# Scores of the second differential attention issued per head with both query tiles together, constant loads moved to another DMA queue, and small warm-up and output-queue adjustments

A Trainium2 kernel in Tile, reviewed for correctness before it was run.

## The reference

~~~python
import jax, jax.numpy as jnp
from jax import lax
import numpy as np
import math
D_MODEL = 2048
BATCH = 1
SEQ = 256
DEPTH = 1
CHUNK = 64
HG_HEADS = 8
HG_DK = 128
HG_DV = 128
HG_WIDTH = HG_HEADS * HG_DV
AT_HEADS = 16
AT_DH = 64
AT_WIDTH = AT_HEADS * AT_DH
LEFT_CHUNKS = 8
BAND = (LEFT_CHUNKS + 1) * CHUNK
REL_CLIP = 256
N_REL = 2 * REL_CLIP + 1
D_FF = 4 * D_MODEL
N_BRANCH = 2
EPS = 1e-6
D_IN = 4 * HG_WIDTH + 3 * AT_WIDTH + N_BRANCH * D_MODEL
SPLIT_POINTS = (HG_WIDTH, 2 * HG_WIDTH, 3 * HG_WIDTH, 4 * HG_WIDTH,
                4 * HG_WIDTH + AT_WIDTH, 4 * HG_WIDTH + 2 * AT_WIDTH, 4 * HG_WIDTH + 3 * AT_WIDTH)
def rms_norm(x, w):
    xf = x.astype(jnp.float32)
    y = xf * lax.rsqrt(jnp.mean(xf * xf, axis=-1, keepdims=True) + EPS)
    return (y * w.astype(jnp.float32)).astype(x.dtype)
def hgrn2_scan(q, k, v, log_g):
    B, H, T, DK = q.shape
    DV = v.shape[-1]
    nc = T // CHUNK
    def to_chunks(a):
        return a.reshape(B, H, nc, CHUNK, a.shape[-1]).transpose(2, 0, 1, 3, 4)
    causal = jnp.tril(jnp.ones((CHUNK, CHUNK), dtype=bool))
    def step(S, inp):
        qc, kc, vc, gc = inp
        b = jnp.cumsum(gc, axis=2)
        o_inter = jnp.einsum('bhtk,bhkv->bhtv', qc * jnp.exp(b), S)
        diff = b[:, :, :, None, :] - b[:, :, None, :, :]
        decay = jnp.exp(jnp.where(causal[:, :, None], diff, -jnp.inf))
        scores = jnp.einsum('bhtk,bhtsk,bhsk->bhts', qc, decay, kc)
        o_intra = jnp.einsum('bhts,bhsv->bhtv', scores, vc)
        b_last = b[:, :, -1:, :]
        S_new = jnp.exp(b_last[:, :, 0, :])[..., None] * S + jnp.einsum(
            'bhsk,bhsv->bhkv', kc * jnp.exp(b_last - b), vc)
        return S_new, o_inter + o_intra
    S0 = jnp.zeros((B, H, DK, DV), jnp.float32)
    _, o = lax.scan(step, S0, (to_chunks(q), to_chunks(k), to_chunks(v), to_chunks(log_g)))
    return o.transpose(1, 2, 0, 3, 4).reshape(B, H, T, DV)
def chunk_band_attention(q, k, v, rel_bias):
    B, H, T, Dh = q.shape
    nc = T // CHUNK
    pad = LEFT_CHUNKS * CHUNK
    kp = jnp.pad(k, ((0, 0), (0, 0), (pad, 0), (0, 0)))
    vp = jnp.pad(v, ((0, 0), (0, 0), (pad, 0), (0, 0)))
    idx = (jnp.arange(nc) * CHUNK)[:, None] + jnp.arange(BAND)[None, :]
    kb = kp[:, :, idx, :]
    vb = vp[:, :, idx, :]
    qc = q.reshape(B, H, nc, CHUNK, Dh)
    valid = idx >= pad
    t = jnp.arange(CHUNK)
    j = jnp.arange(BAND)
    rel = t[:, None] + pad - j[None, :]
    rel_idx = jnp.clip(rel, -REL_CLIP, REL_CLIP) + REL_CLIP
    bias = rel_bias[:, rel_idx].astype(jnp.float32)
    s = jnp.einsum('bhnqd,bhnkd->bhnqk', qc, kb).astype(jnp.float32) * (Dh ** -0.5) + bias[:, None]
    s = jnp.where(valid[:, None, :], s, -jnp.inf)
    p = jax.nn.softmax(s, axis=-1).astype(v.dtype)
    o = jnp.einsum('bhnqk,bhnkd->bhnqd', p, vb)
    return o.reshape(B, H, T, Dh)
def mixer_block(u, w_in, lb, hg_norm_w, rel_bias, w_branch_a, w_branch_b, w_out):
    B, T, _ = u.shape
    z = u @ w_in
    hq, hf, hi, hg, aq, ak, av, gates = jnp.split(z, SPLIT_POINTS, axis=-1)
    def to_heads(a, h):
        return a.reshape(B, T, h, -1).transpose(0, 2, 1, 3)
    f = jax.nn.sigmoid(hf.astype(jnp.float32))
    g = lb + (1.0 - lb) * f
    log_g = jnp.log(g)
    kk = 1.0 - g
    q = jax.nn.silu(hq.astype(jnp.float32)) * (HG_DK ** -0.5)
    o = hgrn2_scan(to_heads(q, HG_HEADS), to_heads(kk, HG_HEADS),
                   to_heads(hi.astype(jnp.float32), HG_HEADS), to_heads(log_g, HG_HEADS))
    o = o.transpose(0, 2, 1, 3)
    o = rms_norm(o, hg_norm_w) * jax.nn.silu(hg.reshape(B, T, HG_HEADS, HG_DV).astype(jnp.float32))
    y_a = o.reshape(B, T, HG_WIDTH).astype(u.dtype)
    ya = chunk_band_attention(to_heads(aq, AT_HEADS), to_heads(ak, AT_HEADS),
                              to_heads(av, AT_HEADS), rel_bias)
    y_b = ya.transpose(0, 2, 1, 3).reshape(B, T, AT_WIDTH)
    gate_a, gate_b = jnp.split(jax.nn.sigmoid(gates), 2, axis=-1)
    merged = gate_a * (y_a @ w_branch_a) + gate_b * (y_b @ w_branch_b)
    return merged @ w_out
def first_inputs(seed: int = 0) -> dict:
    key = jax.random.key(seed)
    ks = jax.random.split(key, 13)
    f32 = jnp.float32
    x = jax.random.normal(ks[0], (BATCH, SEQ, D_MODEL), f32)
    w_in = jax.random.normal(ks[1], (DEPTH, D_MODEL, D_IN), f32) * D_MODEL ** -0.5
    lb_logits = jax.random.normal(ks[2], (DEPTH + 1, HG_WIDTH), f32)
    hg_norm_w = 1.0 + 0.02 * jax.random.normal(ks[3], (DEPTH, HG_DV), f32)
    rel_bias = 0.1 * jax.random.normal(ks[4], (DEPTH, AT_HEADS, N_REL), f32)
    w_branch_a = jax.random.normal(ks[5], (DEPTH, HG_WIDTH, D_MODEL), f32) * HG_WIDTH ** -0.5
    w_branch_b = jax.random.normal(ks[6], (DEPTH, AT_WIDTH, D_MODEL), f32) * AT_WIDTH ** -0.5
    w_out = jax.random.normal(ks[7], (DEPTH, D_MODEL, D_MODEL), f32) * D_MODEL ** -0.5
    norm_mix_w = 1.0 + 0.02 * jax.random.normal(ks[8], (DEPTH, D_MODEL), f32)
    norm_mlp_w = 1.0 + 0.02 * jax.random.normal(ks[9], (DEPTH, D_MODEL), f32)
    w_up = jax.random.normal(ks[10], (DEPTH, D_MODEL, D_FF), f32) * D_MODEL ** -0.5
    w_down = jax.random.normal(ks[11], (DEPTH, D_FF, D_MODEL), f32) * D_FF ** -0.5
    norm_final_w = 1.0 + 0.02 * jax.random.normal(ks[12], (D_MODEL,), f32)
    return {"x": x, "w_in": w_in, "lb_logits": lb_logits, "hg_norm_w": hg_norm_w,
            "rel_bias": rel_bias, "w_branch_a": w_branch_a, "w_branch_b": w_branch_b,
            "w_out": w_out, "norm_mix_w": norm_mix_w, "norm_mlp_w": norm_mlp_w,
            "w_up": w_up, "w_down": w_down, "norm_final_w": norm_final_w}
def first_block(x, w_in, lb_logits, hg_norm_w, rel_bias, w_branch_a, w_branch_b, w_out,
              norm_mix_w, norm_mlp_w, w_up, w_down, norm_final_w):
    lb_all = jnp.cumsum(jax.nn.softmax(lb_logits.astype(jnp.float32), axis=0), axis=0)
    h = x
    for l in range(DEPTH):
        h = h + mixer_block(rms_norm(h, norm_mix_w[l]), w_in[l], lb_all[l], hg_norm_w[l],
                            rel_bias[l], w_branch_a[l], w_branch_b[l], w_out[l])
        u = rms_norm(h, norm_mlp_w[l])
        h = h + jnp.square(jax.nn.relu(u @ w_up[l])) @ w_down[l]
    return rms_norm(h, norm_final_w)
N_META = 16
GRID_W = 64
Q_BLOCK = 128
HEAD_DIM = 128
MIX_WIDTH = D_MODEL
A_WIDTH = MIX_WIDTH // 2
A_HEADS = A_WIDTH // HEAD_DIM
A_KV_HEADS = 2
A_GROUP = A_HEADS // A_KV_HEADS
B_WIDTH = MIX_WIDTH - A_WIDTH
B_V_DIM = HEAD_DIM
B_QK_DIM = HEAD_DIM // 2
B_HEADS = B_WIDTH // B_V_DIM
ROPE_THETA = 10000.0
NORM_EPS = 1e-6
A_Q_COLS = A_HEADS * HEAD_DIM
A_KV_COLS = A_KV_HEADS * HEAD_DIM
A_GATE_COLS = A_WIDTH
B_QK_COLS = B_HEADS * 2 * B_QK_DIM
B_V_COLS = B_HEADS * B_V_DIM
B_GATE_COLS = B_WIDTH
IN_PROJ_SIZES = (A_Q_COLS, A_KV_COLS, A_KV_COLS, A_GATE_COLS,
                 B_QK_COLS, B_QK_COLS, B_V_COLS, B_GATE_COLS)
IN_PROJ_WIDTH = sum(IN_PROJ_SIZES)
SPLIT_POINTS_2 = tuple(int(c) for c in np.cumsum(IN_PROJ_SIZES)[:-1])
def rmsnorm(x, g):
    xf = x.astype(jnp.float32)
    r = lax.rsqrt(jnp.mean(xf * xf, axis=-1, keepdims=True) + NORM_EPS)
    return (xf * r * g.astype(jnp.float32)).astype(x.dtype)
def alibi_slopes(n_heads):
    return 2.0 ** (-8.0 * (jnp.arange(n_heads, dtype=jnp.float32) + 1.0) / n_heads)
def axial_angles(grid_pos):
    axis_dim = HEAD_DIM // 2
    inv_freq = ROPE_THETA ** (-jnp.arange(0, axis_dim, 2, dtype=jnp.float32) / axis_dim)
    return grid_pos.astype(jnp.float32)[:, None] * inv_freq[None, :]
def rope_half(x, ang):
    x1, x2 = jnp.split(x, 2, axis=-1)
    c, s = jnp.cos(ang), jnp.sin(ang)
    return jnp.concatenate([x1 * c - x2 * s, x2 * c + x1 * s], axis=-1)
def axial_rope(x, ang_row, ang_col):
    xf = x.astype(jnp.float32)
    xr, xc = jnp.split(xf, 2, axis=-1)
    return jnp.concatenate([rope_half(xr, ang_row), rope_half(xc, ang_col)], axis=-1).astype(x.dtype)
def sweep_query_blocks(attend, qs, qpos):
    meta_out = attend(tuple(q[..., :N_META, :] for q in qs), qpos[:N_META])
    n_real = qpos.shape[0] - N_META
    n_blk = n_real // Q_BLOCK
    def to_blocks(a):
        a = a[..., N_META:, :]
        a = a.reshape(a.shape[:-2] + (n_blk, Q_BLOCK, a.shape[-1]))
        return jnp.moveaxis(a, -3, 0)
    blk_q = tuple(to_blocks(q) for q in qs)
    blk_pos = qpos[N_META:].reshape(n_blk, Q_BLOCK)
    out = lax.map(lambda args: attend(args[0], args[1]), (blk_q, blk_pos))
    out = jnp.moveaxis(out, 0, -3)
    out = out.reshape(out.shape[:-3] + (n_real, out.shape[-1]))
    return jnp.concatenate([meta_out, out], axis=-2)
def heads_first(t, n_heads, d):
    b, l, _ = t.shape
    return t.reshape(b, l, n_heads, d).transpose(0, 2, 1, 3)
def gqa_axial_mixer(qa, ka, va, q_g, k_g, ang_row, ang_col, pos):
    b, l, _ = qa.shape
    q = axial_rope(rmsnorm(heads_first(qa, A_HEADS, HEAD_DIM), q_g), ang_row, ang_col)
    k = axial_rope(rmsnorm(heads_first(ka, A_KV_HEADS, HEAD_DIM), k_g), ang_row, ang_col)
    v = heads_first(va, A_KV_HEADS, HEAD_DIM)
    q = q.reshape(b, A_KV_HEADS, A_GROUP, l, HEAD_DIM)
    scale = 1.0 / math.sqrt(HEAD_DIM)
    def attend(qs, qpos):
        s = jnp.einsum('bkgqd,bksd->bkgqs', qs[0], k).astype(jnp.float32) * scale
        p = jax.nn.softmax(s, axis=-1)
        return jnp.einsum('bkgqs,bksd->bkgqd', p.astype(v.dtype), v)
    o = sweep_query_blocks(attend, (q,), pos)
    return o.transpose(0, 3, 1, 2, 4).reshape(b, l, A_WIDTH)
def diff_attn_mixer(qb, kb, vb, lq1, lk1, lq2, lk2, sub_g, lambda_init, pos):
    b, l, _ = qb.shape
    q = qb.reshape(b, l, B_HEADS, 2, B_QK_DIM).transpose(0, 2, 3, 1, 4)
    k = kb.reshape(b, l, B_HEADS, 2, B_QK_DIM).transpose(0, 2, 3, 1, 4)
    q1, q2 = q[:, :, 0], q[:, :, 1]
    k1, k2 = k[:, :, 0], k[:, :, 1]
    v = heads_first(vb, B_HEADS, B_V_DIM)
    lam = (jnp.exp(jnp.sum(lq1.astype(jnp.float32) * lk1.astype(jnp.float32)))
           - jnp.exp(jnp.sum(lq2.astype(jnp.float32) * lk2.astype(jnp.float32)))
           + lambda_init)
    slopes = alibi_slopes(B_HEADS)
    kpos = pos.astype(jnp.float32)
    scale = 1.0 / math.sqrt(B_QK_DIM)
    def attend(qs, qpos):
        dist = jnp.abs(qpos.astype(jnp.float32)[:, None] - kpos[None, :])
        bias = -slopes[:, None, None] * dist[None]
        s1 = jnp.einsum('bhqd,bhkd->bhqk', qs[0], k1).astype(jnp.float32) * scale + bias
        s2 = jnp.einsum('bhqd,bhkd->bhqk', qs[1], k2).astype(jnp.float32) * scale + bias
        a = jax.nn.softmax(s1, axis=-1) - lam * jax.nn.softmax(s2, axis=-1)
        return jnp.einsum('bhqk,bhkd->bhqd', a.astype(v.dtype), v)
    o = sweep_query_blocks(attend, (q1, q2), pos)
    o = rmsnorm(o, sub_g) * (1.0 - lambda_init)
    return o.transpose(0, 2, 1, 3).reshape(b, l, B_WIDTH)
def second_inputs(seed: int = 0) -> dict:
    key = jax.random.key(seed)
    ks = jax.random.split(key, 13)
    f32 = jnp.float32
    return {
        "x": jax.random.normal(ks[0], (BATCH, SEQ, D_MODEL), f32),
        "meta_tokens": jax.random.normal(ks[1], (N_META, D_MODEL), f32),
        "pre_norm_g": 1.0 + 0.02 * jax.random.normal(ks[2], (DEPTH, D_MODEL), f32),
        "w_in": jax.random.normal(ks[3], (DEPTH, D_MODEL, IN_PROJ_WIDTH), f32) * D_MODEL ** -0.5,
        "q_norm_g": 1.0 + 0.02 * jax.random.normal(ks[4], (DEPTH, HEAD_DIM), f32),
        "k_norm_g": 1.0 + 0.02 * jax.random.normal(ks[5], (DEPTH, HEAD_DIM), f32),
        "lambda_q1": 0.1 * jax.random.normal(ks[6], (DEPTH, B_QK_DIM), f32),
        "lambda_k1": 0.1 * jax.random.normal(ks[7], (DEPTH, B_QK_DIM), f32),
        "lambda_q2": 0.1 * jax.random.normal(ks[8], (DEPTH, B_QK_DIM), f32),
        "lambda_k2": 0.1 * jax.random.normal(ks[9], (DEPTH, B_QK_DIM), f32),
        "subln_g": 1.0 + 0.02 * jax.random.normal(ks[10], (DEPTH, B_V_DIM), f32),
        "w_out": jax.random.normal(ks[11], (DEPTH, MIX_WIDTH, D_MODEL), f32) * MIX_WIDTH ** -0.5,
        "post_norm_g": 1.0 + 0.02 * jax.random.normal(ks[12], (DEPTH, D_MODEL), f32),
    }
def second_block(x, meta_tokens, pre_norm_g, w_in, q_norm_g, k_norm_g, lambda_q1, lambda_k1,
              lambda_q2, lambda_k2, subln_g, w_out, post_norm_g):
    b, n_real, _ = x.shape
    meta = jnp.broadcast_to(meta_tokens.astype(x.dtype)[None], (b, N_META, D_MODEL))
    h = jnp.concatenate([meta, x], axis=1)
    seq_len = N_META + n_real
    pos = jnp.arange(seq_len, dtype=jnp.int32)
    rows = n_real // GRID_W
    grid_row = jnp.concatenate([jnp.zeros((N_META,), jnp.int32),
                                jnp.repeat(jnp.arange(rows, dtype=jnp.int32), GRID_W)])
    grid_col = jnp.concatenate([jnp.zeros((N_META,), jnp.int32),
                                jnp.tile(jnp.arange(GRID_W, dtype=jnp.int32), rows)])
    ang_row = axial_angles(grid_row)
    ang_col = axial_angles(grid_col)
    for layer in range(DEPTH):
        lambda_init = 0.8 - 0.6 * math.exp(-0.3 * layer)
        hn = rmsnorm(h, pre_norm_g[layer])
        proj = jnp.einsum('bld,dc->blc', hn, w_in[layer])
        qa, ka, va, ga, qb, kb, vb, gb = jnp.split(proj, SPLIT_POINTS_2, axis=-1)
        ya = gqa_axial_mixer(qa, ka, va, q_norm_g[layer], k_norm_g[layer],
                             ang_row, ang_col, pos) * jax.nn.silu(ga)
        yb = diff_attn_mixer(qb, kb, vb, lambda_q1[layer], lambda_k1[layer], lambda_q2[layer],
                             lambda_k2[layer], subln_g[layer], lambda_init, pos) * jax.nn.silu(gb)
        y = jnp.einsum('blc,cd->bld', jnp.concatenate([ya, yb], axis=-1), w_out[layer])
        h = h + rmsnorm(y, post_norm_g[layer])
    return h[:, N_META:, :]
def setup_inputs(seed=0):
    out = dict(first_inputs(seed))
    for name, value in second_inputs(seed + 1).items():
        if name != "x":
            out[name + "_2"] = value
    return out
def reference(
    x, w_in, lb_logits, hg_norm_w, rel_bias, w_branch_a, w_branch_b, w_out, norm_mix_w,
    norm_mlp_w, w_up, w_down, norm_final_w, meta_tokens_2, pre_norm_g_2, w_in_2, q_norm_g_2,
    k_norm_g_2, lambda_q1_2, lambda_k1_2, lambda_q2_2, lambda_k2_2, subln_g_2, w_out_2,
    post_norm_g_2,
):
    x = first_block(
        x, w_in, lb_logits, hg_norm_w, rel_bias, w_branch_a, w_branch_b, w_out, norm_mix_w,
        norm_mlp_w, w_up, w_down, norm_final_w,
    )
    return second_block(
        x, meta_tokens_2, pre_norm_g_2, w_in_2, q_norm_g_2, k_norm_g_2, lambda_q1_2,
        lambda_k1_2, lambda_q2_2, lambda_k2_2, subln_g_2, w_out_2, post_norm_g_2,
    )
_drawn_inputs = setup_inputs
def setup_inputs(seed=0):
    import zlib
    import numpy as np
    out = dict(_drawn_inputs(seed))
    spreads = {}
    factors = {'hg_norm_w': 6.973,
     'rel_bias': 6.157,
     'norm_mix_w': 4.584,
     'norm_mlp_w': 2.704,
     'q_norm_g_2': 8.0,
     'k_norm_g_2': 8.0,
     'lambda_q1_2': 3.106,
     'subln_g_2': 4.403,
     'post_norm_g_2': 3.845}
    for name, (base, spread) in spreads.items():
        noise = np.random.default_rng([zlib.crc32(name.encode()), seed]).standard_normal(out[name].shape)
        drawn = base * np.exp(spread * noise) if base else spread * noise
        out[name] = __import__('jax').numpy.asarray(drawn.astype(out[name].dtype))
    for name, factor in factors.items():
        out[name] = (out[name] * factor).astype(out[name].dtype)
    return out
~~~

## The kernel before

This version passed the check below.

Parts that the change does not touch are left out, as marked.

~~~python
from collections import deque
from contextlib import ExitStack
import concourse.bass as bass
import concourse.tile as tile
from concourse import mybir
from concourse._compat import with_exitstack
F32 = mybir.dt.float32
F32R = mybir.dt.float32r
U8 = mybir.dt.uint8
AF = mybir.ActivationFunctionType
ALU = mybir.AluOpType
AX = mybir.AxisListType
P = 128
D = 2048
NCH = 512
EPS = 1e-6
META = 16
NKEY = 256 + META
HI_AHEAD, LO_AHEAD, N_HI, N_LO = 3, 2, 4, 3
C_LB, C_MIX, C_MLP, C_PRE, C_HG, C_SUB = 0, 16, 32, 48, 64, 65
@with_exitstack
def two_blocks_kernel(
# ... lines 23 to 47 left out
):
    nc = tc.nc
    raw_p = ctx.enter_context(tc.tile_pool(name="raw", bufs=3))
    wh_p = ctx.enter_context(tc.tile_pool(name="whp", bufs=N_HI))
    wl_p = ctx.enter_context(tc.tile_pool(name="wlp", bufs=N_LO))
    op_p = ctx.enter_context(tc.tile_pool(name="op", bufs=8))
    res_p = ctx.enter_context(tc.tile_pool(name="res", bufs=4))
    c4_p = ctx.enter_context(tc.tile_pool(name="c4", bufs=10))
    w2_p = ctx.enter_context(tc.tile_pool(name="w2", bufs=10))
    sm_p = ctx.enter_context(tc.tile_pool(name="sm", bufs=16))
    cst = ctx.enter_context(tc.tile_pool(name="cst", bufs=1))
    acc_p = ctx.enter_context(tc.tile_pool(name="acc", bufs=4, space=bass.MemoryType.PSUM))
    sp_p = ctx.enter_context(tc.tile_pool(name="sp", bufs=4, space=bass.MemoryType.PSUM))
# ... lines 61 to 64 left out
    def c4(shape):
        return c4_p.tile(shape, F32, tag="c4", name=nm("c4_"))
    def w2(shape):
        return w2_p.tile(shape, F32, tag="w2", name=nm("w2_"))
    def sm(shape):
        return sm_p.tile(shape, F32, tag="sm", name=nm("sm_"))
    def ps(shape):
        return sp_p.tile(shape, F32, tag="sp", name=nm("sp_"))
# ... lines 73 to 76 left out
    ident = cst.tile([P, P], F32, name="ident")
    colt = cst.tile([P, 66], F32, name="colt")
    masks = cst.tile([P, 5, P], U8, name="masks")
    mhalf = cst.tile([P, 8], F32, name="mhalf")
    junk = cst.tile([P, NCH], mybir.dt.bfloat16, name="junk")
    lbt = cst.tile([P, 3, 8], F32, name="lbt")
    rstat = cst.tile([P, 24], F32, name="rstat")
# ... lines 84 to 90 left out
    def op_tile(name, g):
        t = op_p.tile([P, 2, 4, NKEY], F32R, tag="op", name=nm(f"op_{name}{g}_"))
        return t
    def split(dst, k0, n, src, scale=None):
        if scale is None or not isinstance(scale, (list, tuple)):
            hi, lo = dst[:, 0, k0:k0 + n, 0:256], dst[:, 1, k0:k0 + n, 0:256]
# ... lines 97 to 107 left out
    def xpose_split(src, name, g, colscale=None, one=None):
        dst = op_tile(name, g)
        if name == "z":
            mt = mt_t[0][:, 4 * g:4 * g + 4, :]
            act(out=dst[:, 0, :, 256:NKEY], in_=mt, func=AF.Copy)
            tt_(out=dst[:, 1, :, 256:NKEY], in0=mt, in1=dst[:, 0, :, 256:NKEY].bitcast(F32), op=ALU.subtract)
        for half in range(2):
            p = ps([P, 2, 256])
            for k in range(2):
                for t in range(2):
                    c = (half * 2 + k) * P
                    nc.tensor.transpose(p[:, k, t * P:(t + 1) * P], src[:, t, c:c + P], ident_)
            if colscale is not None:
                sc = [colt[:, colscale + 4 * g + 2 * half + k:colscale + 4 * g + 2 * half + k + 1] for k in range(2)]
            else:
                sc = one
            split(dst, 2 * half, 2, p, sc)
# ... lines 125 to 141 left out
    def gap(mid):
        if not mid:
            advance(post)
        if not mid or fast[0]:
            advance(bg)
    def require(key):
# ... lines 148 to 171 left out
    class Job:
        def __init__(self, w, r0, c0, name, groups, evac, keys=False):
            self.w, self.r0, self.c0, self.name = w, r0, c0, name
            self.groups = list(range(groups)) if isinstance(groups, int) else groups
            self.evac, self.keys = evac, keys
            self.nk, self.nc = (8, 256) if keys else (4, NCH)
        def pieces(self):
            if self.keys:
# ... lines 180 to 182 left out
    def run_stream():
# ... lines 184 to 186 left out
        def issue(pi, between=None):
# ... lines 188 to 190 left out
            t = raw_p.tile([P, j.nk, j.nc], F32, tag="raw", name=nm("raw"))
# ... lines 192 to 194 left out
            elif pi == 1:
                cuts = (0, 2, 4)
            else:
                cuts = (0, j.nk)
            for a, b in zip(cuts, cuts[1:]):
                nc.sync.dma_start(out=t[:, a:b, :], in_=src[:, a:b, :])
                if between is not None:
                    between(b)
# ... lines 203 to 208 left out
        def prep_hi(i):
# ... lines 210 to 212 left out
            wh = wh_p.tile([P, j.nk // 2, j.nc], F32R, tag="wh", name=nm("wh"))
            for k in ((0, 1), (1, 2)) if i < 2 else ((0, j.nk // 2),):
                if i < 8:
                    first_hi(i, *k)
                k = slice(*k)
                act(out=wh[:, k], in_=t[:, k], func=AF.Copy)
            whl[i] = [wh, None]
        def prep_lo(i):
# ... lines 221 to 225 left out
            wl = whl[i][1] = wl_p.tile([P, j.nk // 2, j.nc], F32R, tag="wl", name=nm("wl"))
            for k in ((0, 1), (1, 2)) if i < 2 else ((0, j.nk // 2),):
                if i < 8:
                    first_lo(i, *k)
# ... lines 230 to 236 left out
        def multiply(i, acc, t, kk):
# ... lines 238 to 241 left out
            sl = slice(t * P, (t + 1) * P)
            for n, (a, b) in enumerate(((0, wh), (1, wh), (0, wl)) if i < 2 else ((0, wh), (0, wl), (1, wh))):
                st = g == j.groups[0] and kk == 0 and n == 0
                en = g == j.groups[-1] and kk == 3 and n == 2
                if j.keys:
                    nc.tensor.matmul(acc, lhsT=b[:, k, sl], rhs=xt[:, a, kk, :], start=st, stop=en)
                else:
                    nc.tensor.matmul(acc, lhsT=xt[:, a, kk, sl], rhs=b[:, k, :], start=st, stop=en)
        start(issue)
        for i in range(HI_AHEAD):
# ... lines 252 to 256 left out
        for i, (pi, h) in enumerate(halves):
# ... lines 258 to 263 left out
            xt = ops[j.name, g]
            first = g == j.groups[0] and kts[0] == 0
            last = g == j.groups[-1] and kts[-1] == 3
            if first:
                accs = [acc_p.tile([P, NKEY if j.keys else NCH], F32, tag="acc", name=nm("acc")) for _ in range(2)]
# ... lines 269 to 277 left out
                break
            if i < 2:
                for kk in kts:
                    for t in range(2):
                        multiply(i, accs[t], t, kk)
                gap(True)
            else:
                for t in range(2):
                    for kk in kts:
                        multiply(i, accs[t], t, kk)
                    if t == 0:
                        gap(True)
            del whl[i]
            if last:
                if ji[0] == 0:
                    late[i + 7] = j.evac, accs
                else:
                    j.evac(accs)
                ji[0] += 1
            if i in late:
                f, a = late.pop(i)
                f(a)
            gap(False)
        while post or bg:
            advance(post)
            advance(bg)
    xres = [None] * 4
    r1 = rstat[:, 0:2]
    r1q = rstat[:, 2:4]
    def load_x(g):
        t = res_p.tile([P, 2, NCH], F32, tag="res", name=nm("res"))
        nc.sync.dma_start(out=t, in_=x[:, g * NCH:(g + 1) * NCH].rearrange("(t p) c -> p t c", p=P))
        xres[g] = t
    xts = []
    def start(issue):
        wm = w2([P, P])
        nc.vector.memset(wm, 0.0)
        nc.vector.memset(mhalf, -0.5)
        nc.scalar.dma_start(out=colt, in_=cols)
        for g in range(4):
            xts.append(c4([P, 4, 256]))
        srcs = [xT[g * 512:(g + 1) * 512, :].rearrange("(k p) t -> p k t", p=P) for g in range(4)]
        nc.scalar.dma_start(out=xts[0][:, 0:1], in_=srcs[0][:, 0:1])
        act(out=junk[:, 0:8], in_=mhalf, func=AF.Copy)
        p = ps([P, P])
        for _ in range(9):
            nc.tensor.matmul(p, lhsT=wm, rhs=wm, start=True, stop=True)
        def x_part(g, k0, k1):
            nc.sync.dma_start(out=xts[g][:, k0:k1], in_=srcs[g][:, k0:k1])
        issue(0, lambda b: x_part(0, b, {1: 2, 2: 4}[b]) if b < 4 else x_part(1, 0, 2))
        issue(1, lambda b: x_part(1, 2, 4) if b < 4 else x_part(2, 0, 4))
        issue(2)
        x_part(3, 0, 4)
        nc.gpsimd.dma_start(out=ident, in_=ident_d)
        def rest():
            for _ in range(5):
                yield True
            mf = c4([P, 5, P])
            nc.gpsimd.dma_start(out=mf, in_=masks_d)
            yield True
            ss = sm([P, 8])
            for g in range(4):
                for t in range(2):
                    act(out=junk, in_=xres[g][:, t, :], func=AF.Square, accum_out=ss[:, t * 4 + g:t * 4 + g + 1])
                yield True
                if g in (0, 1):
                    yield True
            s2 = sm([P, 2])
            nc.vector.tensor_reduce(out=s2, in_=ss.rearrange("p (t g) -> p t g", t=2), axis=AX.X, op=ALU.add)
            rsqrt_of(s2, D, r1, 2)
            ts_(out=r1q, in0=r1, scalar1=0.125, scalar2=None, op0=ALU.mult)
            flags.add("r1")
            nc.vector.tensor_copy(out=masks, in_=mf)
            l0, l1 = colt[:, C_LB:C_LB + 8], colt[:, C_LB + 8:C_LB + 16]
            e = sm([P, 16])
            m = sm([P, 8])
            tt_(out=m, in0=l0, in1=l1, op=ALU.max)
            tt_(out=e[:, 0:8], in0=l0, in1=m, op=ALU.subtract)
            tt_(out=e[:, 8:16], in0=l1, in1=m, op=ALU.subtract)
            act(out=e, in_=e, func=AF.Exp)
            tt_(out=m, in0=e[:, 0:8], in1=e[:, 8:16], op=ALU.add)
            nc.vector.reciprocal(out=m, in_=m)
            tt_(out=lbt[:, 0], in0=e[:, 0:8], in1=m, op=ALU.mult)
            ts_(out=lbt[:, 1], in0=lbt[:, 0], scalar1=-1.0, scalar2=1.0, op0=ALU.mult, op1=ALU.add)
            yield True
        post.append(rest())
    def first_hi(i, k0, k1):
        g = i // 2
        if g not in first_ops:
            first_ops[g] = op_tile("u", g)
            ops["u", g] = first_ops[g]
        for k in range(2 * (i % 2) + k0, 2 * (i % 2) + k1):
            act(out=first_ops[g][:, 0, k, 0:256], in_=xts[g][:, k], func=AF.Copy,
                scale=colt[:, C_MIX + 4 * g + k:C_MIX + 4 * g + k + 1])
    def first_lo(i, k0, k1):
        g = i // 2
        for k in range(2 * (i % 2) + k0, 2 * (i % 2) + k1):
            stt(out=first_ops[g][:, 1, k, 0:256], in0=xts[g][:, k], scalar=colt[:, C_MIX + 4 * g + k:C_MIX + 4 * g + k + 1],
                in1=first_ops[g][:, 0, k, 0:256].bitcast(F32), op0=ALU.mult, op1=ALU.subtract)
    first_ops = {}
    def ev_act(func, store, r):
        def f(accs):
            ensure("rr2" if r is rr2 else "r1")
            t = c4([P, 2, NCH])
            for k in range(2):
                act(out=t[:, k, :], in_=accs[k], func=func, scale=r[:, k:k + 1])
            store(t)
        return f
    def ev_scale(store, r):
        def f(accs):
            ensure("rr2" if r is rr2 else "r1")
            t = c4([P, 2, NCH])
            for k in range(2):
                ts_(out=t[:, k, :], in0=accs[k], scalar1=r[:, k:k + 1], scalar2=None, op0=ALU.mult)
            store(t)
        return f
# ... lines 394 to 400 left out
    def scan(pair, grp):
        c = (pair % 2) * 256
        hf, hq = nat["hf", grp], nat["hq", grp]
        p = ps([P, 2, 256])
        for h in range(2):
            for t in range(2):
                nc.tensor.transpose(p[:, h, t * P:(t + 1) * P], hf[:, t, c + h * P:c + (h + 1) * P], ident_)
        tot = w2([P, 2, 256])
        kq = w2([P, 2, 256])
        for h in range(2):
            hd = 2 * pair + h
            ts_(out=tot[:, h], in0=p[:, h], scalar1=lbt[:, 1, hd:hd + 1], scalar2=lbt[:, 0, hd:hd + 1],
                op0=ALU.mult, op1=ALU.add)
        ts_(out=kq, in0=tot, scalar1=-1.0, scalar2=1.0, op0=ALU.mult, op1=ALU.add)
        yield True
        p = ps([P, 2, 256])
        for h in range(2):
            for t in range(2):
                nc.tensor.transpose(p[:, h, t * P:(t + 1) * P], hq[:, t, c + h * P:c + (h + 1) * P], ident_)
        qp = w2([P, 2, 256])
        act(out=qp, in_=p, func=AF.Copy, scale=128.0 ** -0.5)
        if pair % 2 == 1:
            del nat["hf", grp], nat["hq", grp]
        yield True
        def scores():
            p = ps([P, 4, P])
            for h in range(2):
                for t in range(2):
                    s = slice(t * P, (t + 1) * P)
                    nc.tensor.matmul(p[:, 2 * h + t, :], lhsT=kq[:, h, s], rhs=qp[:, h, s], start=True, stop=True)
            return p
        sc = w2([P, 4, P])
        p = scores()
        tt_(out=sc, in0=p, in1=ident_.unsqueeze(1).to_broadcast([P, 4, P]), op=ALU.mult)
        tt_(out=qp, in0=qp, in1=tot, op=ALU.mult)
        yield True
        totf = tot.rearrange("p h t -> p (h t)")
        small = w2([P, 512])
        off = 0
        for lev in range(1, 8):
            half = 1 << (lev - 1)
            if lev < 6:
                p = scores()
                nc.vector.copy_predicated(out=sc, mask=masks[:, lev - 1].unsqueeze(1).to_broadcast([P, 4, P]), data=p)
            else:
                p = ps([P, 4, half])
                for b in range(0, P, 2 * half):
                    for h in range(2):
# ... lines 449 to 452 left out
                for b in range(0, P, 2 * half):
                    nc.vector.tensor_copy(out=sc[b:b + half, :, b + half:b + 2 * half], in_=p[b:b + half])
            kv = kq.rearrange("p h (b two i) -> p (h b) two i", two=2, i=half)
            qv = qp.rearrange("p h (b two i) -> p (h b) two i", two=2, i=half)
# ... lines 457 to 465 left out
            yield True
        p = ps([P, 2, P])
        for h in range(2):
            nc.tensor.matmul(p[:, h, :], lhsT=kq[:, h, 0:P], rhs=qp[:, h, P:256], start=True, stop=True)
        s01 = w2([P, 2, P])
        act(out=s01, in_=p, func=AF.Copy)
        yield True
        while ("hg", grp) not in nat:
            yield False
        hi, hg = nat["hi", grp], nat["hg", grp]
        p = ps([P, 2, 2, P])
        for h in range(2):
            v = slice(c + h * P, c + (h + 1) * P)
            nc.tensor.matmul(p[:, 0, h, :], lhsT=sc[:, 2 * h, :], rhs=hi[:, 0, v], start=True, stop=True)
            nc.tensor.matmul(p[:, 1, h, :], lhsT=s01[:, h, :], rhs=hi[:, 0, v], start=True, stop=False)
            nc.tensor.matmul(p[:, 1, h, :], lhsT=sc[:, 2 * h + 1, :], rhs=hi[:, 1, v], start=False, stop=True)
        ss = sm([P, 4])
        for t in range(2):
            for h in range(2):
                act(out=junk[:, 0:P], in_=p[:, t, h, :], func=AF.Square, accum_out=ss[:, 2 * t + h:2 * t + h + 1])
        y = w2([P, 2, 256])
        tt_(out=y, in0=p.rearrange("p t h v -> p t (h v)"), in1=hg[:, :, c:c + 256], op=ALU.mult)
        rr = sm([P, 4])
        rsqrt_of(ss, 128.0, rr, 4)
        yield True
        for t in range(2):
            for h in range(2):
                v = y[:, t, h * P:(h + 1) * P]
                ts_(out=v, in0=v, scalar1=rr[:, 2 * t + h:2 * t + h + 1], scalar2=None, op0=ALU.mult)
        yield True
        p = ps([P, 2, 256])
        for h in range(2):
            for t in range(2):
# ... lines 499 to 508 left out
    def start_scan(grp):
        def f():
            bg.append(both(scan(2 * grp, grp), scan(2 * grp + 1, grp)))
        return f
    def band(c):
        tbs = []
        def load_bias(h4):
            t = c4([P, 4, 256])
            nc.gpsimd.dma_start(out=t, in_=relb[8 * c + 4 * h4:8 * c + 4 * h4 + 4].rearrange("h p j -> p h j"))
            nc.gpsimd.memset(t[0:64, :, 192:256], -1e30)
            tbs.append(t)
        load_bias(0)
        tr = {}
        for key in ("ak", "aq"):
            src = nat.pop((key, c))
            dst = c4([P, 4, 256])
            for half in range(2):
                p = ps([P, 2, 256])
                for k in range(2):
                    for t in range(2):
# ... lines 529 to 532 left out
            tr[key] = dst
        kT, qT = tr["ak"], tr["aq"]
        while ("av", c) not in nat:
            yield False
        av = nat["av", c]
        yb = c4([P, 2, NCH])
        sT, pT, st = {}, {}, {}
        o = {}
        for j in range(16 + 4):
            if j == 5:
                load_bias(1)
            if j % 4 == 0 and j < 16:
                pr = j // 4
                if pr % 2 == 0:
                    st[pr // 2] = sm([P, 2, 4])
                pair_p = [ps([P, 384]) for _ in range(2)]
                for b in range(2):
                    for e in range(2):
                        q0, k0 = qT[64 * e:64 * e + 64, pr], kT[64 * e:64 * e + 64, pr]
                        if b == 0:
                            nc.tensor.matmul(pair_p[e][:, 0:P], lhsT=q0[:, 0:P], rhs=k0[:, 0:P], start=True, stop=True)
# ... lines 554 to 643 left out
    ss1 = cst.tile([P, 8], F32, name="ss1")
    ss2 = cst.tile([P, 8], F32, name="ss2")
# ... lines 646 to 694 left out
    st2 = cst.tile([P, 8], F32, name="st2")
    qkg = cst.tile([P, 2, P], F32, name="qkg")
    ropet = {}
    mt_t = [None]
    rbc = cst.tile([P, NKEY], F32, name="rbc")
# ... lines 700 to 749 left out
    def ev2_keysT(c, sub):
        def f(accs):
            ensure("rbc")
            if sub == 0:
                nat["kb", c] = c4([P, 4, NKEY])
            for k in range(2):
                tt_(out=nat["kb", c][:, 2 * sub + k], in0=accs[k], in1=rbc, op=ALU.mult)
            if sub == 1:
                flags.add(("kb", c))
                bg.append(att_b(c))
        return f
    def ev2_nat(key, sub, meta_shape, then=None):
        def f(accs):
            t = c4([P, 2, NKEY])
            for k in range(2):
                nc.scalar.copy(out=t[:, k], in_=accs[k])
            post.append(back(t))
        def back(t):
            for _ in range(2):
                yield False
            if sub == 0:
                nat[key] = c4([P, 2, NCH]), w2(meta_shape)
                nc.gpsimd.memset(nat[key][1], 0.0)
            v, m = nat[key]
            m2 = m.rearrange("p a b d -> p (a b d)")
            p = ps([P, 2, 2, P])
            for k in range(2):
                for tt in range(2):
                    nc.tensor.transpose(p[:, tt, k, :], t[:, k, tt * P:(tt + 1) * P], ident_)
            cs = slice(256 * sub, 256 * sub + 256)
            for tt in range(2):
                ts_(out=v[:, tt, cs], in0=p[:, tt].rearrange("p k d -> p (k d)"), scalar1=rr2[:, tt:tt + 1], scalar2=None,
                    op0=ALU.mult)
            yield True
            p = ps([META, 256])
            for k in range(2):
                nc.tensor.transpose(p[:, k * P:(k + 1) * P], t[:, k, 256:NKEY], ident_)
            act(out=m2[0:META, cs], in_=p, func=AF.Copy, scale=st2[0:META, 0:1])
            if sub == 1:
                flags.add(key)
# ... lines 790 to 793 left out
    def rope(v, nh, qk, t):
        tab = ropet["t"]
        w = w2([P, nh, P])
        v5 = v.rearrange("p h (a two i) -> p h a two i", a=2, two=2)
        w5 = w.rearrange("p h (a two i) -> p h a two i", a=2, two=2)
# ... lines 799 to 803 left out
    def head_norm(v, nh, dst, parts=P):
        s = sm([P, 8])
        for h in range(nh):
            act(out=junk[0:parts, 0:P], in_=v[:, h], func=AF.Square, accum_out=s[0:parts, h:h + 1])
        ts_(out=s[0:parts, 0:nh], in0=s[0:parts, 0:nh], scalar1=1.0 / P, scalar2=EPS, op0=ALU.mult, op1=ALU.add)
        nc.gpsimd.tensor_tensor(out=dst, in0=s[0:parts, 0:nh], in1=mhalf[0:parts, 0:nh], op=ALU.pow)
    kvA = {}
    def keys_a():
# ... lines 812 to 815 left out
        kvA["v"], kvA["m"] = kv, vmA
        rk = sm([P, 2, 2])
        rm = sm([META, 2])
        for t in range(2):
            head_norm(kv[:, t, 0:256].rearrange("p (h d) -> p h d", d=P), 2, rk[:, t])
# ... lines 821 to 823 left out
        for t in range(2):
            v = kv[:, t, 0:256].rearrange("p (h d) -> p h d", d=P)
            rope(v, 2, 1, t)
            for h in range(2):
                ts_(out=v[:, h], in0=v[:, h], scalar1=rk[:, t, h:h + 1], scalar2=None, op0=ALU.mult)
            yield True
        for h in range(2):
            stt(out=vmA[0:META, 0, h], in0=vmA[0:META, 0, h], scalar=rm[:, h:h + 1], in1=qkg[0:META, 1], op0=ALU.mult, op1=ALU.mult)
        yield True
        yield False
        kT = c4([P, 2, NKEY])
        for h in range(2):
            p = ps([P, NKEY])
            for t in range(2):
                nc.tensor.transpose(p[:, t * P:(t + 1) * P], kv[:, t, h * P:(h + 1) * P], ident_)
            nc.tensor.transpose(p[:, 256:NKEY], vmA[0:META, 0, h], ident[0:META, 0:META])
            nc.scalar.copy(out=kT[:, h], in_=p)
        kvA["k"] = kT
        flags.add("keysA")
        yield True
    def transposed(src, dst, scales=None):
        for half in range(2):
            p = ps([P, 2, 256])
            for k in range(2):
                for t in range(2):
                    cc = (2 * half + k) * P
                    nc.tensor.transpose(p[:, k, t * P:(t + 1) * P], src[:, t, cc:cc + P], ident_)
            if scales is None:
                nc.scalar.copy(out=dst[:, 2 * half:2 * half + 2, 0:256], in_=p)
            else:
                for k in range(2):
                    act(out=dst[:, 2 * half + k, 0:256], in_=p[:, k], func=AF.Copy, scale=scales[2 * half + k])
            yield True
    def gated(o, gate, name, g, rs=None):
# ... lines 858 to 865 left out
    def att_a(c):
        while "keysA" not in flags:
            yield False
        qa = nat.pop(("qa", c))
        rq = sm([P, 2, 4])
        for t in range(2):
            head_norm(qa[:, t].rearrange("p (h d) -> p h d", d=P), 4, rq[:, t])
            yield True
        for t in range(2):
            rope(qa[:, t].rearrange("p (h d) -> p h d", d=P), 4, 0, t)
            yield True
            for _ in range(3):
                yield False
        qT = c4([P, 4, 256])
        yield from transposed(qa, qT)
        o = c4([P, 2, NCH])
        kT, v, vmA = kvA["k"], kvA["v"], kvA["m"]
        scale = 1.0 / 128.0 ** 0.5
        sT, pT, rs = {}, {}, {}
        for j in range(16 + 4):
            if j % 2 == 0 and j < 16:
                i = j // 2
                h, t = i // 2, i % 2
                p = ps([P, NKEY])
                nc.tensor.matmul(p, lhsT=qT[:, h, t * P:(t + 1) * P], rhs=kT[:, c], start=True, stop=True)
                z = sm([P, 4])
                nc.vector.tensor_reduce(out=z[:, 0:1], in_=p, axis=AX.X, op=ALU.max)
                ts_(out=z[:, 1:2], in0=rq[:, t, h:h + 1], scalar1=scale, scalar2=None, op0=ALU.mult)
                ts_(out=z[:, 0:1], in0=z[:, 0:1], scalar1=z[:, 1:2], scalar2=-1.0, op0=ALU.mult, op1=ALU.mult)
                s = padded()
                act(out=s[:, 0:NKEY], in_=p, func=AF.Exp, bias=z[:, 0:1], scale=z[:, 1:2], accum_out=z[:, 2:3])
                sT[i], rs[i] = s, z
            if j % 2 == 1:
                pb = ps([P, 4, P])
                n = (j - 3) // 2
                if 0 <= n < 8:
                    probs_T(sT.pop(n), pb)
                u = n - 1
                h, t = u // 2, u % 2
            if j % 2 == 1 and 0 <= u < 8:
                p = pb[:, 3]
                w = pT.pop(u)
# ... lines 908 to 910 left out
                nc.tensor.matmul(p, lhsT=w[:, 2, :], rhs=vmA[:, 1, c], start=False, stop=True)
            if j % 2 == 1 and 0 <= n < 8:
                pT[n] = probs_out(pb)
                nc.vector.reciprocal(out=rs[n][:, 3:4], in_=rs[n][:, 2:3])
            if j % 2 == 1 and 0 <= u < 8:
                act(out=o[:, t, h * P:(h + 1) * P], in_=p, func=AF.Copy, scale=rs.pop(u)[:, 3:4])
            yield True
        post.append(gated(o, ("ga2", c), "y", c))
        if c == 1:
            kvA.clear()
            ropet.clear()
    def padded():
        s = w2([P, 384])
        nc.gpsimd.memset(s[:, NKEY:384], 0.0)
        return s
    def probs_T(s, p):
        nc.tensor.transpose(p[:, 0, :], s[:, 0:P], ident_)
        nc.tensor.transpose(p[:, 1, :], s[:, P:256], ident_)
        nc.tensor.transpose(p[:, 2, :], s[:, 256:384], ident_)
    def probs_out(p):
        w = w2([P, 3, P])
        nc.vector.tensor_copy(out=w, in_=p[:, 0:3])
        return w
    def att_b(c):
        for _ in range(2):
            yield False
        kT = nat.pop(("kb", c))
        while ("qb", c) not in nat:
            yield False
        yield True
        yield False
        qb = nat.pop(("qb", c))
        qT = c4([P, 4, 256])
        yield from transposed(qb, qT, [0.125 * 2.0 ** (4 * c + h + 1) for h in range(4)])
        while ("vb", c) not in flags:
            yield False
        yield True
        yield False
        vb, vmB = nat.pop(("vb", c))
        o = c4([P, 2, NCH])
        ss, ri, rn = sm([P, 8]), sm([P, 8]), sm([P, 8])
        eT, pT, st = {}, {}, {}
        for j in range(16 + 6):
            if j % 2 == 1 and 0 <= (j - 3) // 2 < 8:
                u = (j - 3) // 2
                z, e = st.pop(u), eT[u]
                nc.vector.reciprocal(out=z[:, 6:8], in_=z[:, 4:6])
                nc.vector.tensor_copy(out=ri[:, u:u + 1], in_=z[:, 6:7])
                ts_(out=z[:, 7:8], in0=z[:, 7:8], scalar1=z[:, 4:5], scalar2=st2[:, 1:2], op0=ALU.mult, op1=ALU.mult)
                stt(out=e[0][:, 0:NKEY], in0=e[1], scalar=z[:, 7:8], in1=e[0][:, 0:NKEY], op0=ALU.mult, op1=ALU.add)
            if j % 2 == 0 and j < 16:
                i = j // 2
                h, t = i // 2, i % 2
                slope = 2.0 ** -(4 * c + h + 1)
                e, z = [], sm([P, 8])
                for k in range(2):
                    p = ps([P, NKEY])
                    if k == 0:
                        s = padded()
                    else:
                        s = w2([P, NKEY])
                    nc.tensor.matmul(p, lhsT=qT[64 * k:64 * k + 64, h, t * P:(t + 1) * P], rhs=kT[64 * k:64 * k + 64, h],
                                     start=True, stop=True)
                    nc.vector.tensor_tensor_reduce(out=s[:, 0:NKEY], in0=p, in1=dist[:, t], scale=1.0, scalar=-3.0e38,
                                                   op0=ALU.add, op1=ALU.max, accum_out=z[:, k:k + 1])
                    e.append(s)
                ts_(out=z[:, 2:4], in0=z[:, 0:2], scalar1=-slope, scalar2=None, op0=ALU.mult)
                for k in range(2):
                    act(out=e[k][:, 0:NKEY], in_=e[k][:, 0:NKEY], func=AF.Exp, bias=z[:, 2 + k:3 + k], scale=slope, accum_out=z[:, 4 + k:5 + k])
                eT[i], st[i] = e, z
            if j % 2 == 1:
                pb = ps([P, 4, P])
                n = (j - 5) // 2
                if 0 <= n < 8:
                    probs_T(eT.pop(n)[0], pb)
                u = n - 1
                h, t = u // 2, u % 2
            if j % 2 == 1 and 0 <= u < 8:
                p = pb[:, 3]
                w = pT.pop(u)
                hs = slice(h * P, (h + 1) * P)
                nc.tensor.matmul(p, lhsT=w[:, 0, :], rhs=vb[:, 0, hs], start=True, stop=False)
                nc.tensor.matmul(p, lhsT=w[:, 1, :], rhs=vb[:, 1, hs], start=False, stop=False)
                nc.tensor.matmul(p, lhsT=w[:, 2, :], rhs=vmB[:, h // 2, h % 2], start=False, stop=True)
            if j % 2 == 1 and 0 <= n < 8:
                pT[n] = probs_out(pb)
            if j % 2 == 1 and 0 <= u < 8:
                act(out=o[:, t, hs], in_=p, func=AF.Copy, scale=ri[:, u:u + 1])
                act(out=junk[:, 0:P], in_=p, func=AF.Square, scale=ri[:, u:u + 1], accum_out=ss[:, u:u + 1])
            yield True
        rsqrt_of(ss, 128.0, rn, 8)
        ts_(out=rn, in0=rn, scalar1=1.0 - 0.2, scalar2=None, op0=ALU.mult)
        yield True
        for u in range(8):
            h, t = u // 2, u % 2
            v = o[:, t, h * P:(h + 1) * P]
            ts_(out=v, in0=v, scalar1=rn[:, u:u + 1], scalar2=None, op0=ALU.mult)
        yield True
        post.append(gated(o, ("gb2", c), "y", 2 + c, rs=colt[:, C_SUB:C_SUB + 1]))
    dist = cst.tile([P, 2, NKEY], F32, name="dist")
    ssy = cst.tile([P, 8], F32, name="ssy")
    ry = rstat[:, 18:20]
    yt = [None] * 4
    pgs = {}
    def ev_last(c):
        def f(accs, t=None):
            if t in (None, 0):
                pgs[c] = w2([P, NCH])
                nc.gpsimd.dma_start(out=pgs[c], in_=post_g[:, c * NCH:(c + 1) * NCH].broadcast_to([P, NCH]))
                yt[c] = c4([P, 2, NCH])
            y = yt[c]
            for k in range(2) if t is None else (t,):
                act(out=junk, in_=accs[k], func=AF.Square, accum_out=ssy[:, 4 * k + c:4 * k + c + 1])
                if t is not None:
                    s2 = sm([P, 1])
                    nc.vector.tensor_reduce(out=s2, in_=ssy[:, 4 * k:4 * k + 4], axis=AX.X, op=ALU.add)
                    rsqrt_of(s2, D, ry[:, k:k + 1], 1)
                tt_(out=y[:, k, :], in0=accs[k], in1=pgs[c], op=ALU.mult)
            if t is None:
                return
            for b in range(4):
                stt(out=yt[b][:, t, :], in0=yt[b][:, t, :], scalar=ry[:, t:t + 1], in1=xres[b][:, t, :],
                    op0=ALU.mult, op1=ALU.add)
                q = nc.sync if b % 2 == t else nc.scalar
                q.dma_start(out=out[t * P:(t + 1) * P, b * NCH:(b + 1) * NCH], in_=yt[b][:, t, :])
        return f
    def J(w, r0, c0, name, groups, evac, keys=False):
        jobs.append(Job(w, r0, c0, name, groups, evac, keys))
    for grp in range(2):
        o = NCH * grp
        J(w_in, 0, 1024 + o, "u", 4, ev_act(AF.Sigmoid, put(("hf", grp)), r1))
        J(w_in, 0, 0 + o, "u", 4, ev_act(AF.Silu, put(("hq", grp), start_scan(grp)), r1))
        J(w_in, 0, 2048 + o, "u", 4, ev_scale(put(("hi", grp)), r1))
        J(w_in, 0, 3072 + o, "u", 4, ev_act(AF.Silu, put(("hg", grp)), r1))
    for c in range(2):
        o = NCH * c
        J(w_in, 0, 5120 + o, "u", 4, ev_scale(put(("ak", c)), r1))
        J(w_in, 0, 4096 + o, "u", 4, ev_scale(put(("aq", c), start_band(c)), r1q))
        J(w_in, 0, 6144 + o, "u", 4, ev_scale(put(("av", c)), r1))
    def gates(c):
        J(w_in, 0, 7168 + NCH * c, "u", 4, ev_act(AF.Sigmoid, put(("ga", c)), r1))
        J(w_in, 0, 9216 + NCH * c, "u", 4, ev_act(AF.Sigmoid, put(("gb", c)), r1))
    def branches(c):
        J(w_branch_a, 0, NCH * c, "ya", 2, ev_branch_a(c))
        J(w_branch_b, 0, NCH * c, "yb", 2, ev_branch_b(c))
    gates(0)
    gates(1)
    gates(2)
    gates(3)
    branches(0)
    branches(1)
    branches(2)
    branches(3)
    for c in range(4):
        J(w_out, 0, NCH * c, "mg", 4, ev_out(c))
    for q in range(4):
        for c in range(4):
            J(w_up, 0, 2048 * q + NCH * c, "v", 4, ev_up(q, c))
            if q == 3 and c == 0:
                jobs[-1].evac = (lambda f: lambda accs: (f(accs), bg.append(prep2())))(jobs[-1].evac)
        for c in range(4):
            J(w_down, 2048 * q, NCH * c, f"h{q}", 4, ev_down(c) if q < 3 else ev_down_last(c))
    def proj_a(c):
        J(w_in_2, 0, NCH * c, "z", 4, ev2_scale(put(("qa", c), lambda: bg.append(att_a(c)))))
    def proj_b(c):
        for u in range(2):
            J(w_in_2, 0, 3584 + NCH * c + 256 * u, "z", 4, ev2_keysT(c, u), True)
        J(w_in_2, 0, 2560 + NCH * c, "z", 4, ev2_scale(put(("qb", c))))
        for u in range(2):
# ... lines 1080 to 1095 left out
def _consts():
    import numpy as np
    f = np.float32
    ident = np.eye(P, dtype=f)
    masks = np.zeros((P, 5, P), f)
    i = np.arange(P)
# ... lines 1102 to 1116 left out
    kpos = np.concatenate([META + tok, np.arange(META)]).astype(f)
    dist = np.abs((META + tok).astype(f)[:, None] - kpos[None, :])
    dist = np.ascontiguousarray(-dist.reshape(2, P, NKEY).transpose(1, 0, 2)).astype(f)
    return {"ident": ident, "masks": masks, "rope": rope, "dist": dist}
def kernel(**inputs):
    import numpy as _np
# ... lines 1123 to 1135 left out
    feed = [
# ... lines 1137 to 1142 left out
        ("w_out_2", a["w_out_2"][0]), ("post_g", a["post_norm_g_2"]), ("cols", cols),
        ("ident", cst["ident"]), ("masks", cst["masks"]), ("rope", cst["rope"]), ("dist", cst["dist"]),
    ]
    nc = _bacc.Bacc("TRN2", target_bir_lowering=False, num_devices=1)
    arrays, args = {}, []
    for name, v in feed:
        v = _np.ascontiguousarray(v)
        arrays[f"in_{name}_dram"] = v
        args.append(nc.dram_tensor(f"in_{name}_dram", v.shape, _mybir.dt.from_np(v.dtype), kind="ExternalInput").ap())
    args.append(nc.dram_tensor("out_0_dram", (256, D), F32, kind="ExternalOutput").ap())
# ... lines 1153 to 1157 left out
~~~

## The change

In `att_b` the four score matmuls of one head (two query tiles, two key halves) now go out back to back into four PSUM tiles, and the vector and scalar work follows, so TensorE runs a denser burst. The identity and mask constants are loaded from the sync queue a few steps into the stream, which keeps the start of the kernel free for weights and activations. One warm-up matmul is dropped, and the final stores are divided differently between the sync and scalar queues.

~~~diff
--- before.py
+++ after.py
@@ -319,22 +319,22 @@
         srcs = [xT[g * 512:(g + 1) * 512, :].rearrange("(k p) t -> p k t", p=P) for g in range(4)]
         nc.scalar.dma_start(out=xts[0][:, 0:1], in_=srcs[0][:, 0:1])
         act(out=junk[:, 0:8], in_=mhalf, func=AF.Copy)
         p = ps([P, P])
-        for _ in range(9):
+        for _ in range(8):
             nc.tensor.matmul(p, lhsT=wm, rhs=wm, start=True, stop=True)
         def x_part(g, k0, k1):
             nc.sync.dma_start(out=xts[g][:, k0:k1], in_=srcs[g][:, k0:k1])
         issue(0, lambda b: x_part(0, b, {1: 2, 2: 4}[b]) if b < 4 else x_part(1, 0, 2))
         issue(1, lambda b: x_part(1, 2, 4) if b < 4 else x_part(2, 0, 4))
         issue(2)
         x_part(3, 0, 4)
-        nc.gpsimd.dma_start(out=ident, in_=ident_d)
         def rest():
             for _ in range(5):
                 yield True
             mf = c4([P, 5, P])
-            nc.gpsimd.dma_start(out=mf, in_=masks_d)
+            nc.sync.dma_start(out=ident, in_=ident_d)
+            nc.sync.dma_start(out=mf, in_=masks_d)
             yield True
             ss = sm([P, 8])
             for g in range(4):
                 for t in range(2):
@@ -957,28 +957,27 @@
                 nc.vector.reciprocal(out=z[:, 6:8], in_=z[:, 4:6])
                 nc.vector.tensor_copy(out=ri[:, u:u + 1], in_=z[:, 6:7])
                 ts_(out=z[:, 7:8], in0=z[:, 7:8], scalar1=z[:, 4:5], scalar2=st2[:, 1:2], op0=ALU.mult, op1=ALU.mult)
                 stt(out=e[0][:, 0:NKEY], in0=e[1], scalar=z[:, 7:8], in1=e[0][:, 0:NKEY], op0=ALU.mult, op1=ALU.add)
-            if j % 2 == 0 and j < 16:
-                i = j // 2
-                h, t = i // 2, i % 2
+            if j % 4 == 0 and j < 16:
+                h = j // 4
                 slope = 2.0 ** -(4 * c + h + 1)
-                e, z = [], sm([P, 8])
-                for k in range(2):
-                    p = ps([P, NKEY])
-                    if k == 0:
-                        s = padded()
-                    else:
-                        s = w2([P, NKEY])
-                    nc.tensor.matmul(p, lhsT=qT[64 * k:64 * k + 64, h, t * P:(t + 1) * P], rhs=kT[64 * k:64 * k + 64, h],
-                                     start=True, stop=True)
-                    nc.vector.tensor_tensor_reduce(out=s[:, 0:NKEY], in0=p, in1=dist[:, t], scale=1.0, scalar=-3.0e38,
-                                                   op0=ALU.add, op1=ALU.max, accum_out=z[:, k:k + 1])
-                    e.append(s)
-                ts_(out=z[:, 2:4], in0=z[:, 0:2], scalar1=-slope, scalar2=None, op0=ALU.mult)
-                for k in range(2):
-                    act(out=e[k][:, 0:NKEY], in_=e[k][:, 0:NKEY], func=AF.Exp, bias=z[:, 2 + k:3 + k], scale=slope, accum_out=z[:, 4 + k:5 + k])
-                eT[i], st[i] = e, z
+                pq = [[ps([P, NKEY]) for _ in range(2)] for _ in range(2)]
+                for t in range(2):
+                    for k in range(2):
+                        nc.tensor.matmul(pq[t][k], lhsT=qT[64 * k:64 * k + 64, h, t * P:(t + 1) * P],
+                                         rhs=kT[64 * k:64 * k + 64, h], start=True, stop=True)
+                for t in range(2):
+                    z = sm([P, 8])
+                    e = [padded(), w2([P, NKEY])]
+                    for k in range(2):
+                        nc.vector.tensor_tensor_reduce(out=e[k][:, 0:NKEY], in0=pq[t][k], in1=dist[:, t], scale=1.0,
+                                                       scalar=-3.0e38, op0=ALU.add, op1=ALU.max, accum_out=z[:, k:k + 1])
+                    ts_(out=z[:, 2:4], in0=z[:, 0:2], scalar1=-slope, scalar2=None, op0=ALU.mult)
+                    for k in range(2):
+                        act(out=e[k][:, 0:NKEY], in_=e[k][:, 0:NKEY], func=AF.Exp, bias=z[:, 2 + k:3 + k], scale=slope,
+                            accum_out=z[:, 4 + k:5 + k])
+                    eT[2 * h + t], st[2 * h + t] = e, z
             if j % 2 == 1:
                 pb = ps([P, 4, P])
                 n = (j - 5) // 2
                 if 0 <= n < 8:
@@ -1030,9 +1029,9 @@
                 return
             for b in range(4):
                 stt(out=yt[b][:, t, :], in0=yt[b][:, t, :], scalar=ry[:, t:t + 1], in1=xres[b][:, t, :],
                     op0=ALU.mult, op1=ALU.add)
-                q = nc.sync if b % 2 == t else nc.scalar
+                q = nc.sync if t == 0 or b % 2 == 1 else nc.scalar
                 q.dma_start(out=out[t * P:(t + 1) * P, b * NCH:(b + 1) * NCH], in_=yt[b][:, t, :])
         return f
     def J(w, r0, c0, name, groups, evac, keys=False):
         jobs.append(Job(w, r0, c0, name, groups, evac, keys))
~~~

## The check

The check is the build for the chip, then a run in the instruction-level simulator with its race detector on. The run must end, and the outputs must be finite and agree with the reference within bounds. The ways it can end:

A. it passes
B. a data race: two accesses to the same memory (SBUF, PSUM or DRAM) that nothing orders, a PSUM bank conflict among them
C. a semaphore race: a wait that different increments can meet, or an increment or clear that is not ordered with a wait and can change what the wait sees
D. deadlock or hang: instructions wait on each other for ever, whether the build finds the cycle, the simulator stops, or the run times out
E. NaN or inf turns up in an output or on the way
F. wrong values: finite, but they differ from the reference by more than the check allows
G. a read of memory that was never written or still holds another tile's data, or an access out of bounds
H. the build refuses the kernel: no space, an operand or instruction that the hardware rules do not allow, or a check of the builder such as low-precision accumulation
I. the chip stops the program with an error

## The review, before the run

**Identity load, now late.** Tile orders a read after a write only when the write comes first in code order, so a transpose emitted before the load would read unwritten SBUF.
- `rest()` is in `post`, which `gap(False)` advances once per half. Five `yield True` steps put the load near i = 5.
- The first phase takes `xT` already transposed, and the warm-up uses `wm`, so neither needs `ident`.
- The first visible transposes are in `scan`, which `start_scan` appends when job 1 (`hq`) is evacuated, about i = 15.
- That evacuation first calls `ensure("r1")`, and `rest()` sets `r1` after the load. The order therefore holds whatever the pacing.

**Mask load.** `mf` is still c4 tile number five of ten, and `tensor_copy(out=masks, in_=mf)` still follows it. Source and destination are both fp32, so the hardware queue is legal (no cast). The yield count is unchanged, so the `xres` reads do not move.

**PSUM slots.** `acc` has 4 banks and `sp` has 4, which is all 8. `pq` takes all four `sp` slots at once.
- A `[P, 272]` fp32 tile is 1088 bytes, so it fits one bank.
- In the visible generators (`transposed`, `back`, `keys_a`, `att_a`) every `ps` tile is read in the step that writes it, so none is held across a yield.
- The four reduces free the `pq` tiles one by one. `pb` at the next odd j can take the first freed.
- The K=64 matmuls use different row groups but write four different banks, so they cannot collide.

**w2 slots (10): the place that deserves the least trust.** At j = 4h, for h ≥ 2, these are live:
- `e[0]` of 2h-2, `e[0]` and `e[1]` of 2h-1, and `pT` of 2h-3: four tiles.
- Four new score tiles, making 8 where the old code peaked at 6.
- `vmB`, and perhaps `vmA`, making 10. A second `vmB` would make 11.

Going over 10 in code order does not by itself form a cycle.
- `e[1]` of 2h-1 is freed by the combine, which comes behind the four reduces on VectorE, so it does not help a reduce that waits.
- `e[0]` of 2h-2 and `pT` of 2h-3 are freed by transposes and matmuls into `pb`. That needs only an `sp` slot, which the t = 0 reduces free.
- With four slots held elsewhere, six remain. Two new tiles fit, and `pb` work frees the third and the fourth.

The main loop yields only True. Another generator in `bg` should interleave mid-loop only if `advance` lets an earlier waiter preempt. That code is not shown, so a slot deadlock keeps some probability.

**Loop indices.**
- Tiles 2h and 2h+1 are stored at j = 4h. The combine reads u at j = 2u+3 (4h+3 and 4h+5), and the transpose pops n at j = 2n+5. Both come later for every u in 0..7.
- `h` and `t` are reassigned from `u` before the odd-step code uses them. `slope` uses the right h.

**Uninitialised reads.** `padded()` zeroes 272:384 and the reduce writes 0:272, so all 384 columns that `probs_T` reads are written. `z` columns 0 to 5 are written before use, 6 by the reciprocal, and 7 by the same two-column reciprocal.

**sm slots.** Three `z` tiles plus `ss` and `ri` are live during the loop, well under 16.

**Numerics.** The operations, operands, scales and biases are the same as before; only the order of issue differs.

**Warm-up.** Eight or nine matmuls of zeros into a tile that nobody reads makes no difference.

**Output stores.** Every (t, b) block is still stored once, after its `stt`. Only the issuing queue changes, and Tile derives the waits.

Chances: A 86%, B 1%, C 1%, D 7%, E 1%, F 1%, G 2%, H 1%, I 0%.

Forecast: A

## The result

The version passed the check. It also gave the right result on a Trainium2 chip.

## Which parts matter

Each of these was run through the same check:

- the change without its part at lines 331 to 331 (from `nc.gpsimd.dma_start(out=ident, in_=ident_d)`) of the kernel before: passed the check
- the change without its part at lines 336 to 336 (from `nc.gpsimd.dma_start(out=mf, in_=masks_d)`) of the kernel before: was refused by the build ("  line 1151, in kernel: with _tile.TileContext(nc) as tc:")
- the change without its part at lines 961 to 980 (from `if j % 2 == 0 and j < 16:`) of the kernel before: passed the check

## Why

**The identity constant has a single visible writer, and that writer comes early enough.** The change deletes `nc.gpsimd.dma_start(out=ident, in_=ident_d)` from `start` and adds `nc.sync.dma_start(out=ident, in_=ident_d)` in `rest()`, after five `yield True`.
- The earliest readers shown, the transposes in `scan`, come later in code order. `scan` is appended when the `hq` job is evacuated. That evacuation first calls `ensure("r1")`, whose body is left out but which by its use waits for that flag, and `rest()` reaches `flags.add("r1")` only after the load.
- The first products need no identity: `xT` arrives transposed, and the warm-up uses `wm`.

The runs bear on this directly. With the old load also kept, the check passed, so a second write of the same constant did no harm here. With the `rest()` part left out, the build refused the kernel. In that run the masks load stays on gpsimd, as in the passing kernel before. What is new is that no visible line writes `ident`, which makes the missing write the likely cause. The printed line is only a traceback frame at the `TileContext` statement and does not state the reason.

**PSUM slots.** The line `pq = [[ps([P, NKEY]) for _ in range(2)] for _ in range(2)]` takes all four `sp` slots. Each tile is 272 × 4 = 1088 bytes, under one 2 KiB bank, and has its own bank. Each reduce frees one, and the next `pb` needs one. The generators whose reads are shown (`transposed`, `back`, `keys_a`, `att_a`) read a `ps` tile in the step that writes it, so none of theirs is parked across a yield.

**SBUF slots of `w2`.** At j = 4h with h ≥ 2, four older tiles are live in code order: `e[0]` of 2h-2, both tiles of 2h-1, and `pT` of 2h-3. Four new ones make 8 of 10, against 6 before. `vmB` and perhaps `vmA` come on top. The risk was a ring across two pools:
- the reduces of `pq`, earlier in code order, wait for `w2` slots;
- some of those slots are held until the transposes into `pb`, later in code order;
- `pb` waits for an `sp` slot that `pq` holds.

One thing can open the ring. One finished reduce gives `pb` its slot. The build found no deadlock. Whether `w2` ever ran full is not shown.

**Indices and widths.** `eT[2 * h + t], st[2 * h + t] = e, z` stores tiles 2h and 2h+1 at j = 4h. The combine reads tile u at j = 2u+3, and the transposes read tile n at j = 2n+5, always later. `e = [padded(), w2([P, NKEY])]` puts the 384-wide tile first, as `probs_T` needs. With the two swapped, `s[:, 256:384]` would run past a 272-column tile (not run).

**Stores.** The new queue choice still issues each (t, b) block once, after its `stt`.

The change with the old `att_b` loop kept also passed, so the queue moves do not depend on the new loop. The warm-up count and the store queues had no run of their own. No timing is shown, so whether anything became faster is open.

## On a chip

The page "PSUM — Partial Sum Buffer" says that two TensorE writes from different row tiles into one bank and quadrant at the same time raise a collision error or silently give wrong sums; by the code, the two K=64 halves in `pq` write separate tiles, each padded to its own bank. A simulator pass alone leaves such chip behaviour open, but here the chip run also gave the right result. Speed on the chip is not shown.

## The review in hindsight

The forecast of A was right. Two steps decided it.

The first was the identity load. The review did not stop at counting yields but found the line that fixes the order whatever the pacing: "That evacuation first calls `ensure("r1")`, and `rest()` sets `r1` after the load." It also saw that a transpose without an earlier load would read unwritten SBUF. The run without the `rest()` part fits this, since it was refused once no visible line wrote `ident`.

The second was the `w2` count. It found the rise from 6 to 8 and the extra holders, then asked who could free a slot without needing one. That is part of the right question for two pools that wait on each other.

One argument could have been stronger. The review speaks of `e[0]` and `pT` being freed through `pb`, "which the t = 0 reduces free", but those reduces themselves need `w2` slots. It meets this through the figure of six remaining slots, an assumption about other holders. The chance of 7% left on D was a fair price for the `advance` code that is left out.

## What to carry to other kernels

When a constant's load is moved to a later place, find the first reader in code order and the line that forces the load ahead of it. Treat the removal of the old load and the addition of the new one as one edit: here the removal without the addition was refused by the build, while both loads together passed. When several tiles are issued in a burst, count live tiles per pool at the burst, then look for a release that needs no slot from any pool in the ring and, where the engine issues in written order, is not written behind a waiting instruction on that engine.
